# A change to a kernel

A Trainium2 kernel in raw Bass. Each change is traced through the code before it is run; then its result is given, and at the end why.

## The inputs

From the reference program:

~~~python
D_MODEL = 1024
BATCH = 1
SEQ = 256
DEPTH = 2
GRID_W = 64
CTX_LEN = 256
HEAD_DIM = 64
ATT_WIDTH = D_MODEL // 2
ML_WIDTH = D_MODEL // 4
POOL_WIDTH = D_MODEL - ATT_WIDTH - ML_WIDTH
MIX_WIDTH = ATT_WIDTH + ML_WIDTH + POOL_WIDTH
ATT_HEADS = ATT_WIDTH // HEAD_DIM
ATT_KV_HEADS = ATT_HEADS // 4
KV_WIDTH = ATT_KV_HEADS * HEAD_DIM
ML_HEADS = ML_WIDTH // HEAD_DIM
POOL_WINDOWS = (2, 4, 8, 16)
POOL_GROUPS = len(POOL_WINDOWS)
POOL_GROUP_DIM = POOL_WIDTH // POOL_GROUPS
N_GATES = 4 * ML_HEADS
IN_SPLITS = (ATT_WIDTH, KV_WIDTH, KV_WIDTH, ML_WIDTH, ML_WIDTH, ML_WIDTH, ML_WIDTH, N_GATES, POOL_WIDTH)
IN_WIDTH = sum(IN_SPLITS)
IN_OFFSETS = tuple(int(o) for o in np.cumsum(IN_SPLITS)[:-1])
D_FF = -(-8 * D_MODEL // (3 * 256)) * 256
Q_BLOCK = 128
CHUNK = 128
ROPE_THETA = 10000.0
EPS = 1e-6
F32 = jnp.float32
DEPTH_2 = 1
NORM_EPS = 1e-6
D_FF_2 = 2816
ATTN_HEAD_DIM = 64
ATTN_HEADS_PER_GROUP = 4
ATTN_GROUPS = ((128, 1), (512, 4), (2048, 16))
def setup_inputs(seed=0):
    out = dict(first_inputs(seed))
    for name, value in second_inputs(seed + 1).items():
        if name != "x":
            out[name + "_2"] = value
    return out
def setup_inputs(seed=0):
    import zlib
    import numpy as np
    out = dict(_drawn_inputs(seed))
    spreads = {}
    factors = {'q_norm': 8.0,
     'k_norm': 8.0,
     'ml_norm': 7.679,
     'gate_bias_2': 4.885,
     'rwkv_w2_2': 8.0,
     'rwkv_a0_2': 4.299,
     'rwkv_a2_2': 4.651,
     'rwkv_k_k_2': 5.367,
     'rwkv_k_a_2': 3.812,
     'rwkv_ln_w_2': 4.188,
     'rwkv_ln_b_2': 8.0,
     'ffn2_norm_2': 3.095}
    for name, (base, spread) in spreads.items():
        noise = np.random.default_rng([zlib.crc32(name.encode()), seed]).standard_normal(out[name].shape)
        drawn = base * np.exp(spread * noise) if base else spread * noise
        out[name] = jnp.asarray(drawn.astype(out[name].dtype))
    for name, factor in factors.items():
        out[name] = (out[name] * factor).astype(out[name].dtype)
    return out
~~~

## The kernel

This version passes the check below. Parts that the changes do not touch are left out, as marked.

~~~python
from contextlib import ExitStack
import numpy as np
import concourse.bass as bass
from concourse import mybir
F32 = mybir.dt.float32
F32R = mybir.dt.float32r
ALU = mybir.AluOpType
ACT = mybir.ActivationFunctionType
AX = mybir.AxisListType.X
P = 128
D = 1024
KT = D // P
T = 256
TA = 2 * T
# ... lines 15 to 28 left out
UNIT = 2048
# ... lines 30 to 32 left out
AQ, MQ, MO, MK, AK, FM_TILES = 0, 4, 6, 8, 10, 11
# ... lines 34 to 37 left out
def constant_table():
# ... lines 39 to 81 left out
    band = np.zeros((T, 4, T))
    for g, w in enumerate(POOL_WINDOWS):
        lo, hi = np.maximum(t - w // 2, 0), np.minimum(t + w // 2, T)
        s = t[:, None]
        band[:, g] = ((s >= lo) & (s < hi)) / (hi - lo).astype(f32)[None] - (s == t[None])
# ... lines 87 to 95 stand in the diff
    s, t = i[:, None] % CHUNK, np.arange(CHUNK)[None]
    c["gram"] = np.concatenate([s <= t, s < t, s <= t, s < t], 1) * 1.0
    c["eye64"] = (s == t) * 1.0
    lev, levT = [], []
    for l in range(LEVELS):
        b = 1 << l
        low = (s // (2 * b) == t // (2 * b)) & (s % (2 * b) >= b) & (t % (2 * b) < b)
        lev.append(low)
# ... lines 104 to 111 left out
    at, out = 0, {}
# ... lines 113 to 116 left out
CONSTS = constant_table()
COMMON = ("ident", "ones", "blockones", "fold")
BLOCK1 = ("rot1", "cos1", "sin1", "tri0", "tri1", "band", "sel")
BLOCK2 = tuple(k for k in CONSTS if k not in COMMON + BLOCK1)
CONST_AT, COMMON_N = column_map([(k, CONSTS[k].shape[1]) for k in COMMON])
# ... lines 122 to 141 left out
for _l in range(DEPTH):
# ... lines 143 to 153 left out
FM_ORDER = [(MK, True), (MQ, False), (AQ, False), (AQ + 2, False), (AK, True), (MO, False)]
FILL_FROM = 2
# ... lines 156 to 158 left out
    for i, (tile, full) in list(enumerate(FM_ORDER))[FILL_FROM:]:
# ... lines 160 to 180 left out
UNITS, FIRST_OF_KIND = [], {}
# ... lines 182 to 194 left out
for _i in range(ADA_FIRST):
    load_next("ada0", _i)
for _l in range(DEPTH):
    load_all(f"tma{_l}")
    for _i in range(FILL_FROM):
        load_next(f"fm{_l}", _i)
    for _n in range(-1, STEPS):
        for _x, (_p, _i) in enumerate(FILL_UNITS):
# ... lines 203 to 209 left out
        for _i in range(_f):
# ... lines 211 to 214 left out
        for _i in range(len(COLUMNS[f"down{_l}_{_x}"])):
# ... lines 216 to 220 left out
for _n, _, _ in PHASES[[n for n, _, _ in PHASES].index("up2_0"):]:
# ... lines 222 to 224 left out
RAW_UNITS = [u for u, x in enumerate(UNITS) if x[3] == "raw"]
GROUPS, FIRST_GROUP = [], {}
def groups(name, n, banks, act, dve, at=None):
    FIRST_GROUP[name] = len(GROUPS)
    for x in range(n):
        bank = (GROUPS[-1][0] + GROUPS[-1][1]) % 4 if GROUPS else 0
        bank += -bank % banks
        GROUPS.append((bank % 4 if at is None else at[x % len(at)], banks, act, dve))
def ffn_groups(r):
    n = TA if r == 0 else T
    for x, f in enumerate(FFN_PARTS[r]):
        groups(f"up{r}_{x}", f, 2 * n // 512, 1, 1)
        groups(f"down{r}_{x}", KT, 1, 0, 1)
FILL_BANKS = (5, 6)
for _l in range(DEPTH):
# ... lines 240 to 246 stand in the diff
ffn_groups(2)
for _i in range(6):
    groups(f"qk_{_i}", 1, 1, 1 - _i % 2, _i % 2)
FIRST_GROUP["qk"] = FIRST_GROUP["qk_0"]
groups("v", 2, 2, 1, 1)
groups("rkv", 14, 1, 1, 1, (0, 1))
groups("attn_up", 4, 1, 0, 1)
groups("rwkv_out", 4, 1, 0, 1)
groups("w_o", KT, 1, 0, 1)
ffn_groups(3)
ACT_EMPTIED = np.cumsum([g[2] for g in GROUPS]).tolist()
DVE_EMPTIED = np.cumsum([g[3] for g in GROUPS]).tolist()
BEFORE = [max([x for x in range(g) if GROUPS[x][0] < GROUPS[g][0] + GROUPS[g][1] and GROUPS[g][0] < GROUPS[x][0] + GROUPS[x][1]],
              default=None) for g in range(len(GROUPS))]
# ... lines 261 to 266 left out
for _u in SPLIT_UNITS:
    _n, _i = UNITS[_u][:2]
# ... lines 269 to 280 left out
    elif _n[:2] == "fm":
        _l = int(_n[2])
        _end = max(fill_group(_l, x) for x, p in enumerate(FILL[_l]) if p[:2] == ("fm", _i))
    elif _n[:3] == "tmb":
        _l = int(_n[3])
# ... lines 286 to 295 left out
for _s, _u in enumerate(SPLIT_UNITS):
    _n, _i = UNITS[_u][:2]
# ... lines 298 to 311 left out
class Chain:
    def __init__(self, eng, sem):
        self.eng, self.sem, self.n = eng, sem, 0
    def __call__(self, ins):
        ins.then_inc(self.sem, 1)
        self.n += 1
        self.eng.wait_ge(self.sem, self.n)
def build(nc, dram, out):
    ctx = ExitStack()
    with ctx:
        def sb(name, *shape):
            return ctx.enter_context(nc.sbuf_tensor(name, [P, *shape], F32))
        def sem(name):
# ... lines 325 to 330 stand in the diff
        scl = [sb(f"scl{x}", 2, KT, 2) for x in range(DEPTH)]
        eps_col = sb("eps_col", 4)
        late_gain, late_root = sb("late_gain", KT), sb("late_root", KT)
        AREA = 37888
        W_N = W_SLOTS * 2 * UNIT
        FIXED = AREA - 3 * TA - TA - 2 * TA
        PROJ, TM_AT = W_N, W_N + FM_TILES * TA
        H_IN = TM_AT + 4 * TM
        FREE = H_IN + 2 * KT * TA
# ... lines 340 to 346 left out
        assert FREE + 8096 <= AREA - 2 * TA and HIDDEN + 2 * FT * T <= FIXED and FREE2 + 3072 + 1824 <= FIXED
        def over(name, at, shape, dtype=F32R):
            with ExitStack() as room:
                if at:
                    room.enter_context(nc.sbuf_tensor(f"below_{name}", [P, at], F32))
                return room.enter_context(nc.sbuf_tensor(name, [P, *shape], dtype))
# ... lines 353 to 358 stand in the diff
        hidden_both = over("hidden_both", HIDDEN, [max(FFN_PARTS[0]), 2, TA])
        hidden_lat = over("hidden_lat", HIDDEN, [FT, 2, T])
        h_mix = over("h_mix", H_MIX, [KT, 2, T])
        attn = over("attn", ATTN, [2, 2, T])
        y_out = over("y_out", H_MIX, [KT, 2, T])
        merged = over("merged", FREE2, [KT, 2, T])
        work = sb("work", AREA)
        ps = ctx.enter_context(nc.psum_tensor("ps", [P, 8, 512], F32))
        def K(name):
            at, n = CONST_AT[name]
            return const[:, at:at + n]
        def C(name, j=0, n=1, rows=slice(0, P)):
            at, _ = PAR_AT[name]
            return par[rows, at + j:at + j + n]
# ... lines 373 to 383 left out
        proj = work[:, PROJ:TM_AT].rearrange("p (m t) -> p m t", t=TA)
        tm = work[:, TM_AT:H_IN].rearrange("p (k c) -> p k c", c=TM)
        par_in, const_in, first_in, x_in, second_in, lora2_in = (sem(f"{x}_in") for x in ("par", "const", "first", "x", "second", "lora2"))
        loaded = [sem(f"loaded{j}") for j in range(RING)]
        raw_done, unit_done = sem("raw_done"), sem("unit_done")
        w_high, w_low = sem("w_high"), sem("w_low")
        group_done, act_emptied, dve_emptied = sem("group_done"), sem("act_emptied"), sem("dve_emptied")
        chains = {e: sem(f"{e}_chain") for e in ("act", "dve", "pool")}
        stored = sem("stored")
# ... lines 393 to 406 left out
        def raw_unit(eng, x):
            u = RAW_UNITS[x]
            eng.wait_ge(loaded[u % RING], 16 * (u // RING + 1))
            return ring[:, u % RING, :]
        split_upto = {"act": 0, "dve": 0}
        def act_split(act, upto):
            while split_upto["act"] < min(upto, len(SPLIT_UNITS)):
# ... lines 414 to 417 left out
                if HAD[s] is not None:
                    kind, count = RELEASE[HAD[s]]
                    act.wait_ge(group_done if kind == "group" else unit_done, count)
                act.activation(slots[SLOT[s]][:, 0, 0:cols], ring[:, u % RING, 0:cols], ACT.Copy).then_inc(w_high, 1)
                split_upto["act"] += 1
        def dve_split(dve, upto):
            while split_upto["dve"] < min(upto, len(SPLIT_UNITS)):
# ... lines 425 to 428 left out
                dve.tensor_tensor(slots[SLOT[s]][:, 1, 0:cols], ring[:, u % RING, 0:cols], slots[SLOT[s]][:, 0, 0:cols],
                                  ALU.subtract).then_inc(w_low, 1)
# ... lines 431 to 448 left out
        def pe_residual(pe, phase, h, c0, n, kt, norm=None, order=None):
            s0, g0 = FIRST_OF_KIND[phase], FIRST_GROUP[phase]
            order = order or list(range(kt))
            for m in range(KT):
                bank = pe_group(pe, g0 + m)
                for x, k in enumerate(order):
# ... lines 455 to 459 left out
                    if x == kt - 1:
                        mm.then_inc(group_done, 1)
# ... lines 462 to 465 left out
        def dve_residual(dve, phase, c0, n, gates, norm=None):
            s0, g0 = FIRST_OF_KIND[phase], FIRST_GROUP[phase]
            kt = FFN_PARTS[int(phase[4])][int(phase[6])] if phase[:4] == "down" else KT
            for m in range(KT):
                dve_split(dve, s0 + ((m + 1) * kt - 1) // TPU + 1 + AHEAD)
                bank = GROUPS[g0 + m][0]
                dve.wait_ge(group_done, g0 + m + 1)
# ... lines 473 to 485 left out
        def act_residual(act, phase, c0, n, norm=None):
            s0, g0 = FIRST_OF_KIND[phase], FIRST_GROUP[phase]
            kt = FFN_PARTS[int(phase[4])][int(phase[6])] if phase[:4] == "down" else KT
            for m in range(KT):
                act_split(act, s0 + ((m + 1) * kt - 1) // TPU + 1 + AHEAD)
                if norm is not None:
# ... lines 492 to 495 left out
                    if norm in LATE:
                        act.activation(h_lat[:, m, 0, :], xT[:, m, T:TA], ACT.Copy, scale=gain_of(norm, m)).then_inc(h_high, 1)
        norm_sq, norm_add, norm_sum, norm_rt, norm_x = (sem(f"norm_{x}") for x in ("sq", "add", "sum", "rt", "x"))
        h_high, h_low = sem("h_high"), sem("h_low")
        x_ready = sem("x_ready")
# ... lines 501 to 524 left out
        def pe_square_sum(pe, m):
            pe.wait_ge(norm_sq, m + 1)
            pe.matmul(ps[:, 5, :], K("ones"), square[:, square_at(0, m), :], start=(m == 0), stop=(m == KT - 1)).then_inc(norm_sum, 1)
        def pe_square_sums(pe, r):
# ... lines 529 to 532 left out
            pe.matmul(ps[:, 5, 0:n], K("ones"), square[:, square_at(r, KT - 1), 0:n], start=False, stop=True).then_inc(norm_sum, 1)
# ... lines 534 to 545 left out
        def dve_norm(dve, r, dst, scale, low=None, before=None):
# ... lines 547 to 552 left out
            def low_part(m):
                h, shift = low
                for x, (lo, hi) in enumerate(norm_pieces(r)):
                    dve.wait_ge(h_high, H_DONE[r] + m * per + x + 1)
                    src, high, o = dst(m, lo, hi), h[:, m, 0, lo:hi], h[:, m, 1, lo:hi]
# ... lines 558 to 589 left out
        def dve_late_low(dve, norm, m):
            dve.wait_ge(h_high, H_DONE[LATE[norm]] + m + 1)
            dve.scalar_tensor_tensor(out=h_lat[:, m, 1, :], in0=xT[:, m, T:TA], scalar=gain_of(norm, m), in1=h_lat[:, m, 0, :],
                                     op0=ALU.mult, op1=ALU.subtract).then_inc(h_low, 1)
        late_v, late_rt, up_scaled = sem("late_v"), sem("late_rt"), sem("up_scaled")
# ... lines 595 to 629 left out
        h_gated = sem("h_gated")
        def hidden_done(r, x, f):
            return sum(FT for y in range(r)) + sum(FFN_PARTS[r][:x]) + f
        def pe_ffn(pe, r, norm, next_norm):
            hidden, h, n, c0 = ffn_operands(r)
            for x, f in enumerate(FFN_PARTS[r]):
                up = f"up{r}_{x}"
                for i in range(f):
# ... lines 638 to 648 left out
                    mm.then_inc(group_done, 1)
# ... lines 650 to 664 left out
        def act_ffn(act, r, next_norm):
            _, _, n, c0 = ffn_operands(r)
            for x, f in enumerate(FFN_PARTS[r]):
                up = f"up{r}_{x}"
                for i in range(f):
                    g = FIRST_GROUP[up] + i
                    act_split(act, FIRST_OF_KIND[up] + i + 1 + AHEAD)
                    act.wait_ge(group_done, g + 1)
# ... lines 673 to 686 left out
        def dve_ffn(dve, r, gates, next_norm):
            hidden, _, n, c0 = ffn_operands(r)
            for x, f in enumerate(FFN_PARTS[r]):
                up = f"up{r}_{x}"
                for i in range(f):
# ... lines 692 to 694 left out
                    if x and i == 0:
                        dve.wait_ge(group_done, g + 1)
                    if r >= 2:
                        if i == 0:
                            dve_late_root(dve, {2: 4, 3: 7}[r])
                        dve.wait_ge(group_done, g + 1)
# ... lines 701 to 707 left out
                    dve.tensor_tensor(hidden[:, i, 1, :], t, hidden[:, i, 0, :], ALU.subtract).then_inc(h_gated, 1)
# ... lines 709 to 711 left out
        cond_ready, ada_rows, ada_cols = (sem(f"ada_{x}") for x in ("cond", "rows", "cols"))
# ... lines 713 to 720 left out
            mm.then_inc(raw_done, 1)
        def ada_row(x):
            return (stage_buf if x < ADA_UNITS else square)[:, x % 2, 0:ADA_COLS]
# ... lines 724 to 730 stand in the diff
            act.activation(ada_row(x), ps[:, bank, 0:ADA_COLS], ACT.Copy).then_inc(ada_rows, 1)
        def pe_ada(pe):
            pe.wait_ge(cond_ready, 2)
# ... lines 734 to 771 left out
        p_in = [sem(f"p_in{b}") for b in range(2)]
        p_acc, p_taken = sem("p_acc"), sem("p_taken")
# ... lines 774 to 819 left out
        def unit_tokens(layer, full):
            return (0, TA) if full or layer < DEPTH - 1 else (T, T)
        def fm_out(layer, i, m):
            _, n = unit_tokens(layer, FM_ORDER[i][1])
            bank = GROUPS[FIRST_GROUP[f"fm{layer}_{i}"]][0]
            return ps[:, bank + m, 0:n] if n == TA else ps[:, bank, m * n:(m + 1) * n]
        def pe_project(pe, layer):
# ... lines 827 to 839 left out
            mm.then_inc(group_done, 1)
            for i, (tile, full) in enumerate(FM_ORDER[:FILL_FROM]):
                c0, n = unit_tokens(layer, full)
                s = FIRST_OF_KIND[f"fm{layer}"] + i
                pe_group(pe, FIRST_GROUP[f"fm{layer}_{i}"])
                pe_weights(pe, s)
                for m in range(2):
                    for k in range(KT):
                        mm = weight_tile(pe, fm_out(layer, i, m), s, (m * KT + k) * P, P, h_in[:, k, 0, c0:c0 + n],
# ... lines 849 to 851 left out
                mm.then_inc(group_done, 1)
            if layer == DEPTH - 1:
                pe.wait_ge(ml_abs, layer + 1)
                for x in range(EARLY[1] - 1):
                    pe_fill(pe, layer, x)
            pe_gate_columns(pe, layer)
# ... lines 858 to 863 stand in the diff
            eng.wait_ge(group_done, g + 1)
            bank = GROUPS[g][0] + 2 * me
            half = tm[:, 2 * me:2 * me + 2, :]
            copy(half[:, :, MG:AV], ps[:, bank:bank + 2, MG - 4:AV - 4])
            for tt in range(2):
                ins = copy(half[:, tt, MV:MG].rearrange("p (h c) -> p h c", h=4)[:, :, 0:HD],
                           ps[:, bank + tt, 0:4 * HD].rearrange("p (h c) -> p h c", h=4))
            ins.then_inc(mine, 1)
            split(eng, s0 + 2 + (me == 0))
            gate_rows(eng, layer)
# ... lines 874 to 887 stand in the diff
            return FIRST_OF_KIND[f"fm{layer}"] + FILL_FROM + sum(fill_split_step(layer, x) <= step for x in range(len(FILL_UNITS)))
        def pe_fill(pe, layer, x):
            phase, i, m, k0, k1, at, done = FILL[layer][x]
            s, g = FIRST_OF_KIND[f"{phase}{layer}"] + i, fill_group(layer, x)
            bank = GROUPS[g][0]
# ... lines 893 to 895 left out
            for k in range(k0, k1):
                if phase == "fm":
                    c0, n = unit_tokens(layer, FM_ORDER[i][1])
                    mm = weight_tile(pe, ps[:, bank, at:at + n], s, (m * KT + k) * P, P, h_in[:, k, 0, c0:c0 + n],
                                     h_in[:, k, 1, c0:c0 + n], k == 0, k == KT - 1)
                else:
                    tok = slice(m * P, (m + 1) * P)
                    mm = token_tile(pe, ps[:, bank, 0:TMB], s, k % (KT // 2) * TMB, TMB, h_in[:, k, 0, tok], h_in[:, k, 1, tok],
                                    k == 0, k == KT - 1)
            if done:
                mm.then_inc(group_done, 1)
# ... lines 907 to 910 left out
        def act_fill_pieces(act, layer, pieces):
            for x in pieces:
# ... lines 913 to 916 left out
                act.wait_ge(group_done, g + 1)
# ... lines 918 to 931 left out
        qk_ss, qk_rot, qk_r, qk_rt, qk_kb, qk_bc, qk_k = (sem(f"qk_{x}") for x in ("ss", "rot", "r", "rt", "kb", "bc", "k"))
# ... lines 933 to 955 left out
        def pe_qk_tile(pe, layer, step):
# ... lines 957 to 962 left out
            pe.matmul(ps[:, 4, 0:T], rot_gain[x // 4], proj[:, tile, T:TA], start=True, stop=True).then_inc(qk_rot, 1)
# ... lines 964 to 1006 left out
        def dve_keys(dve, layer):
            dve.wait_ge(qk_bc, layer + 1)
            dve.wait_ge(qk_r, 5 * layer + 5)
            dve.tensor_tensor(proj[:, AK, :], proj[:, AK, :], ps[:, 4, :], ALU.mult).then_inc(qk_k, 1)
        at_s, at_max, at_exp, at_p, at_t, at_pt, at_o, at_high, at_out = (
            sem(f"at_{x}") for x in ("scores", "max", "exp", "probs", "turned", "probsT", "o", "high", "out"))
# ... lines 1013 to 1018 left out
        def pe_attention(pe, layer):
# ... lines 1020 to 1023 left out
            for i in range(n + 2):
                if i == 1:
                    pe.wait_ge(pl_low, layer + 1)
                if i < n:
                    if i >= 2:
                        pe.wait_ge(at_exp, base + 2 * i - 2)
                    for x in (2 * i, 2 * i + 1):
                        qt, j, b, nk = units[x]
                        pe.matmul(ps[:, score_bank(x), 0:nk], proj[64 * b:64 * b + 64, AQ + j, qt * P:(qt + 1) * P],
                                  proj[64 * b:64 * b + 64, AK, 0:nk], start=True, stop=True).then_inc(at_s, 1)
# ... lines 1034 to 1059 left out
        def act_attention(act, layer):
            units, base = attention_units(layer), AT_BASE[layer]
            n = len(units)
            for i in range(n + 5):
# ... lines 1064 to 1074 left out
                if 2 <= i < n + 2:
# ... lines 1076 to 1080 left out
                    act.activation(probsT[x % 4][:, 0:nk], ps[:, 6 + x % 2, 0:nk], ACT.Copy).then_inc(at_pt, 1)
                if i >= 5 and units[i - 5][2] == 1:
# ... lines 1083 to 1085 left out
                    act.activation(mix[:, j, 0, qt * P:(qt + 1) * P], ps[:, (x // 2) % 2, 0:P], ACT.Copy).then_inc(at_high, 1)
        def dve_attention(dve, layer):
            units, base = attention_units(layer), AT_BASE[layer]
            n = len(units)
            for i in range(n + 6):
# ... lines 1091 to 1108 left out
                if i >= 6 and units[i - 6][2] == 1:
# ... lines 1110 to 1112 left out
                    dve.tensor_tensor(mix[:, j, 1, qt * P:(qt + 1) * P], ps[:, (x // 2) % 2, 0:P],
                                      mix[:, j, 0, qt * P:(qt + 1) * P], ALU.subtract).then_inc(at_out, 1)
        pl_mean, pl_in, pl_y, pl_high, pl_low = (sem(f"pl_{x}") for x in ("mean", "in", "y", "high", "low"))
# ... lines 1116 to 1149 left out
        def dve_pool_mix(dve, layer):
            c0, n = unit_tokens(layer, False)
            dve.wait_ge(pl_high, layer + 1)
            for g in range(2):
                ins = dve.scalar_tensor_tensor(out=mix[:, 6 + g, 1, c0:c0 + n], in0=ps[:, 5 + g, 0:n],
                                               scalar=C(f"pool_scale{layer}", g), in1=mix[:, 6 + g, 0, c0:c0 + n],
                                               op0=ALU.mult, op1=ALU.subtract)
            ins.then_inc(pl_low, 1)
        ml_t, ml_abs, ml_ln, ml_rows, ml_cols, ml_enm = (
            sem(f"ml_{x}") for x in ("gates_t", "abs", "ln", "rows", "cols", "enm"))
        ml_nb, ml_nbs, ml_s, ml_z, ml_e, ml_ez, ml_p, ml_num, ml_h = (
            sem(f"ml_{x}") for x in ("nb", "nb_sb", "s", "z", "e", "masked", "p", "num", "h"))
        ml_sq, ml_hn, ml_hT = (sem(f"ml_{x}") for x in ("sq", "hn", "hT"))
        ml_cols_taken = sem("ml_cols_taken")
        ma = Area(2 * 2 * UNIT, W_N)
        pbuf = ma(8 * TA).rearrange("p (s d t) -> p s d t", s=4, d=2)
        hsum = pbuf[:, 0].rearrange("p d (t h v) -> p (d t) h v", h=4, v=64)
        vones = tm[:, :, MV:MG].rearrange("p t (h c) -> p t h c", h=4)
        ma = Area(FREE, AREA - 2 * TA)
# ... lines 1169 to 1175 stand in the diff
        qk_sq, qk_scale = ma(TA), ma(40).rearrange("p (m t b) -> p m t b", t=4, b=2)
        rot_gain = [ma(P) for _ in range(2)]
        gated, pooled = nb[:, 0], nb[:, 1]
        probs = [ebuf[:, b, d] for b in range(2) for d in range(2)]
        probsT = [hnum[:, d].rearrange("p t h v -> p (t h v)")[:, b * TA:(b + 1) * TA] for d in range(2) for b in range(2)]
        at_small = proj[:, MK + 1, 0:4 * 64].rearrange("p (k n) -> p k n", k=4)
        key_rows = proj[:, MQ].rearrange("p (r d) -> p r d", d=HD)
# ... lines 1183 to 1202 left out
        def pe_gate_columns(pe, layer):
            pe.wait_ge(ml_rows, layer + 1)
            for k, row in enumerate((ml_pre[:, 0:4:2, :], ml_b)):
                for d in range(2):
                    for tt in range(4):
                        mm = pe.transpose(ps[:, 4, 4 * ((k * 2 + d) * 4 + tt):4 * ((k * 2 + d) * 4 + tt) + 4],
                                          row[:, d, tt * P:(tt + 1) * P], K("ident")[0:4, 0:4])
            mm.then_inc(ml_cols, 1)
        def pe_mlstm(pe, layer):
            c0, _ = unit_tokens(layer, False)
            def running_max(h, d):
                n = 2 * (4 * layer + h) + d
                if h >= 2:
                    pe.wait_ge(qk_r, 5 * layer + 2 * (h - 1))
                if h or d:
# ... lines 1218 to 1224 stand in the diff
                pe.wait_ge(ml_p, 4 * hh + 4)
                if h >= 1:
                    pe.wait_ge(ml_h, hh)
# ... lines 1228 to 1236 left out
            pe.wait_ge(first_in, 16)
# ... lines 1238 to 1240 left out
            for h in range(4):
                hh = 4 * layer + h
                b = 64 * (h % 2)
                for s in range(4):
# ... lines 1245 to 1252 stand in the diff
                    if layer == 0 and step:
                        pe_ada_fold(pe, ADA_FIRST + step - 1)
                    pe_qk_sums_of(pe, layer, step)
# ... lines 1256 to 1269 left out
        def pe_readout(pe, layer):
            pe.wait_ge(ml_hn, layer + 1)
            for tt in ml_tiles(layer):
                for f in range(2):
                    mm = pe.transpose(ps[:, f, tt * P:(tt + 1) * P],
# ... lines 1275 to 1280 stand in the diff
        def act_mlstm(act, layer):
            c0, n = unit_tokens(layer, False)
# ... lines 1283 to 1287 left out
            def take_running_max(h, d):
# ... lines 1289 to 1292 left out
                act.activation(nb[:, h % 2, d, :], ps[:, 4, 0:TA], ACT.Copy).then_inc(ml_nbs, 1)
# ... lines 1294 to 1296 left out
            for h in range(4):
                for s in range(4):
                    for d in range(2):
                        lo, hi = ml_range(s, d, c0)
# ... lines 1301 to 1306 stand in the diff
                    if s in (1, 2) and h < 3:
                        take_running_max(h + 1, s - 1)
                    if step >= 1:
                        act_fill(act, layer, step - 1)
                    act_split(act, fill_upto(layer, step))
            act.wait_ge(act_emptied, ACT_EMPTIED[max(fill_group(layer, x) for x, p in enumerate(FILL[layer])
                                                     if p[0] == "fm" and FM_ORDER[p[1]][0] == MO)])
            act.activation(proj[:, MO:MO + 2, c0:TA], proj[:, MO:MO + 2, c0:TA], ACT.Sigmoid).then_inc(ml_sig, 1)
# ... lines 1315 to 1327 left out
        def act_readout_high(act, layer):
            c0, _ = unit_tokens(layer, False)
            act.wait_ge(ml_mixed, layer + 1)
            act.activation(mix[:, 4:6, 0, c0:TA], gated[:, :, c0:TA], ACT.Copy).then_inc(ml_high, 1)
        ml_hsum, ml_sig, ml_ss, ml_rt, ml_mixed, ml_high = (sem(f"ml_{x}") for x in ("hsum", "sig", "ss", "rt", "mixed", "high"))
        def pool_mlstm(pool, layer):
            c0, _ = unit_tokens(layer, False)
            for h in range(4):
                for s in range(4):
                    for d in range(2):
# ... lines 1338 to 1340 left out
                        if lo <= s * P < hi:
                            diag = ebuf[:, s % 2, d, s * P:(s + 1) * P]
                            pool.tensor_tensor(diag, diag, K(f"tri{d}"), ALU.mult).then_inc(ml_ez, 1)
# ... lines 1344 to 1349 stand in the diff
            link(ins)
            lf, li = ml_pre[:, 1:4:2, :], ml_pre[:, 0:4:2, :]
            dve.scalar_tensor_tensor(out=ml_e1, in0=lf, scalar=-1.0, in1=lf, op0=ALU.mult, op1=ALU.max).then_inc(ml_abs, 1)
            dve_split(dve, FIRST_OF_KIND[f"fm{layer}"] + FILL_FROM + 1)
            dve.wait_ge(ml_ln, layer + 1)
            link(dve.scalar_tensor_tensor(out=lf, in0=lf, scalar=0.0, in1=ml_e1, op0=ALU.min, op1=ALU.subtract))
            z = ml_zero
            B, Dr, M = ml_b, li, ml_max
            def scans(dst, a, b, op):
                dve.tensor_tensor_scan(dst[:, 0, :], a[:, 0, :], b[:, 0, :], 0.0, op, op)
                link(dve.tensor_tensor_scan(dst[:, 1, 0:T][:, ::-1], a[:, 1, 0:T][:, ::-1], b[:, 1, 0:T][:, ::-1], 0.0, op, op))
                link(dve.tensor_tensor_scan(dst[:, 1, T:TA][:, ::-1], a[:, 1, T:TA][:, ::-1], b[:, 1, T:TA][:, ::-1],
                                            dst[:, 1, 0:1], op, op))
# ... lines 1363 to 1370 stand in the diff
            dve.tensor_copy(cols[:, 0].rearrange("p d t h -> p (d t h)"), ps[:, 4, 0:32]).then_inc(ml_cols_taken, 1)
            dve.wait_ge(ml_cols_taken, layer + 1)
            t0 = ml_tiles(layer)[0]
            dve.wait_ge(first_in, 16)
# ... lines 1375 to 1396 left out
            copy = lambda o, i: dve.tensor_copy(o, i)
# ... lines 1398 to 1402 left out
            for n in range(16):
# ... lines 1404 to 1407 left out
                dve.wait_ge(ml_s, m + 1)
                if s == 0 and h >= 1:
                    dve.wait_ge(ml_num, hh)
                for d in range(2):
                    lo, hi = ml_range(s, d, c0)
                    dve.wait_ge(ml_e, 2 * m + d + 1)
                    if lo <= s * P < hi:
                        ez += 1
                        dve.wait_ge(ml_ez, ez)
# ... lines 1417 to 1422 stand in the diff
                dve.wait_ge(ml_p, m + 1)
                if s == 1 and h >= 1:
                    outputs(h - 1)
# ... lines 1426 to 1480 left out
        def two_tiles(pe, phase, i, h, norm=None, late=None):
# ... lines 1482 to 1493 left out
            mm.then_inc(group_done, 1)
        sr_rot, sr_cos, sr_out = (sem(f"sr_{x}") for x in ("rot", "cos", "out"))
        two = lambda v: v.rearrange("p (m t) -> p m t", t=T)
        def pe_qkv(pe):
# ... lines 1498 to 1503 left out
            for c in range(2):
# ... lines 1505 to 1517 left out
                mm.then_inc(group_done, 1)
                if c == 0:
                    pe_rope(pe, 5)
        def qk_emptied(eng, i):
            g = FIRST_GROUP["qk"] + i
            if GROUPS[g][2]:
                eng.wait_ge(act_emptied, ACT_EMPTIED[g])
            else:
                eng.wait_ge(dve_emptied, DVE_EMPTIED[g])
# ... lines 1527 to 1532 left out
        def pool_rope(pool):
            for i in range(6):
# ... lines 1535 to 1537 left out
                pool.tensor_tensor(two(s_cos[i % 2]), qkT[:, 2 * i:2 * i + 2, :],
                                   K("cos2").unsqueeze(1).broadcast_to([P, 2, T]), ALU.mult).then_inc(sr_cos, 1)
# ... lines 1540 to 1545 left out
        def evacuate_qkv(eng, copy, mine, split, me, rope=None):
            for i in range(6):
                g = FIRST_GROUP["qk"] + i
                split(eng, FIRST_OF_KIND["qk"] + i + 1 + AHEAD)
                if GROUPS[g][2 + me]:
                    eng.wait_ge(group_done, g + 1)
                    copy(qkT[:, 2 * i:2 * i + 2, :], ps[:, GROUPS[g][0], :].rearrange("p (m t) -> p m t", t=T)).then_inc(mine, 1)
                if rope and i == 2:
                    eng.wait_ge(second_in, 16)
                if rope and i >= 2:
                    rope(eng, i - 2)
            for c in range(2):
# ... lines 1558 to 1561 left out
                eng.wait_ge(group_done, g + 1)
                copy(vtm[:, me, c * 384:(c + 1) * 384], ps[:, GROUPS[g][0] + me, 0:384]).then_inc(mine, 1)
# ... lines 1564 to 1579 left out
        def act_rkv(act, i):
            g = FIRST_GROUP["rkv"] + i
            n = min(2, R_TILES - RKV_ORDER[i])
            act.wait_ge(group_done, g + 1)
# ... lines 1584 to 1592 left out
        lora_ready = sem("lora_ready")
        S_UNITS = [(qt, hh) for qt in range(2) for hh in range(4)]
        s_max = sem("s_max")
# ... lines 1596 to 1655 left out
        def dve_dilated(dve, step):
            if step < len(S_UNITS):
# ... lines 1658 to 1661 left out
                dve.tensor_tensor(s_masked[:, 0:w], s_scores(w), K(f"see{S_UNITS[step][0]}"), ALU.add).then_inc(s_max, 1)
# ... lines 1663 to 1672 left out
        def dve_dilated_out(dve):
            dve.wait_ge(at_o, SB + len(S_UNITS))
            high, low = (attn[:, :, x, :].rearrange("p m (q t) -> p q m t", q=2) for x in range(2))
            o = ps[:, 3, :].rearrange("p (q m t) -> p q m t", q=2, m=2)
            link(dve.tensor_copy(high, o))
            dve.tensor_tensor(low, o, high, ALU.subtract).then_inc(attn_done, 1)
        attn_done = sem("attn_done")
# ... lines 1680 to 1740 left out
        (rw_kk, rw_ss, rw_mx, rw_rt, rw_lora, rw_sig, rw_ka, rw_log, rw_exp, rw_rk, rw_bon, rw_ops, rw_bonus) = (
            sem(f"rw_{x}") for x in ("kk", "ss", "mx", "rt", "lora", "sig", "ka", "log", "exp", "rk", "bon", "ops", "bonus"))
        (rw_tr, rw_taken, rw_gram, rw_gm, rw_aab, rw_T0, rw_X, rw_P, rw_Pc, rw_U, rw_T, rw_f, rw_fc, rw_z, rw_zc) = (
            sem(f"rw_{x}") for x in ("turned", "taken", "gram", "masked", "aab", "t_0", "x", "p", "p_sb", "tp", "t", "f",
                                     "f_sb", "z", "z_sb"))
        (rs_u, rs_U, rs_s, rs_st, rs_y, gn_y, gn_c, gn_sq, gn_ss, gn_rt, gn_n, gn_gate, gn_t, gn_out, gn_high, gn_done) = (
            sem(f"rs_{x}") for x in ("u", "u_sb", "s", "state", "y", "y_sb", "centred", "sq", "ss", "rt", "normed", "gate",
                                     "turned", "out", "high", "done"))
        gate_taken = sem("gate_taken")
# ... lines 1750 to 1782 left out
        def pe_lengths(pe, g):
# ... lines 1784 to 1787 left out
            pe.matmul(ps[:, 2, :], K("blockones"), flat(e_rn), start=True, stop=True).then_inc(rw_ss, 1)
        def pe_lora(pe, g, x):
# ... lines 1790 to 1793 left out
            rows = slice(64 * x, 64 * x + 64)
# ... lines 1795 to 1798 left out
        def pe_bonus(pe, g):
            pe.wait_ge(rw_rk, g + 1)
            pe.wait_ge(rw_sig, 2 * g + 2)
            pe.matmul(ps[:, 2, :], K("blockones"), flat(e_rn), start=True, stop=True).then_inc(rw_bon, 1)
        def pe_turn(pe, g):
# ... lines 1804 to 1814 left out
            for tt in range(2):
                if tt:
                    pe.wait_ge(rw_taken, 4 * g + 3)
                for q in range(4 * tt, 4 * tt + 4):
# ... lines 1819 to 1821 left out
                    for p in range(2):
                        c = 2 * tt + p
                        rows = slice(64 * p, 64 * p + 64)
# ... lines 1825 to 1840 left out
        def pe_level_p(pe, g, l):
# ... lines 1842 to 1844 left out
            for half in range(2):
# ... lines 1846 to 1848 left out
                for q in range(4 * half, 4 * half + 4):
                    for p in range(2):
                        rows = slice(64 * p, 64 * p + 64)
# ... lines 1852 to 1854 left out
        def pe_level_u(pe, g, l):
            if l == 0:
                pe.wait_ge(rw_taken, 4 * g + 4)
            for half in range(2):
                n = (g * (LEVELS - 1) + l) * 2 + half
                pe.wait_ge(rw_Pc, n + 1)
                for q in range(4 * half, 4 * half + 4):
                    o = (q % 4) * 128
                    for p in range(2):
                        rows = slice(64 * p, 64 * p + 64)
# ... lines 1865 to 1870 left out
        def pe_values(pe, g):
            if g:
                pe.wait_ge(gn_out, g)
            for q in range(8):
                for p in range(2):
                    rows = slice(64 * p, 64 * p + 64)
# ... lines 1877 to 1879 left out
        def pe_solved(pe, g):
            pe.wait_ge(rw_T, (g + 1) * (LEVELS - 1) * 2)
            for q in range(8):
                tt, j, hb = unit_of(q)
                for p in range(2):
                    rows = slice(64 * p, 64 * p + 64)
# ... lines 1886 to 1889 left out
            for q in range(8):
                for p in range(2):
                    rows = slice(64 * p, 64 * p + 64)
# ... lines 1893 to 1895 left out
        def pe_scan_step(pe, g, c):
            tt, p = c // 2, c % 2
            rows = slice(64 * p, 64 * p + 64)
# ... lines 1899 to 2010 left out
        def act_turned(act, g):
            for x, (bank, dst) in enumerate(((4, g_at), (5, g_bh), (2, g_v), (7, g_kh))):
                act.wait_ge(rw_tr, 4 * g + x + 1)
                act.activation(dst, ps[:, bank, :].rearrange("p (q d) -> p q d", d=HD), ACT.Copy).then_inc(rw_taken, 1)
        def act_level(act, g, l):
            for half in range(2):
                n = (g * (LEVELS - 1) + l) * 2 + half
                act.wait_ge(rw_P, n + 1)
                act.activation(g_P[:, 4 * half:4 * half + 4, :], by_unit(ps[:, 4 + half, 0:256], 4), ACT.Copy).then_inc(rw_Pc, 1)
        def act_values(act, g):
            act.wait_ge(rw_f, g + 1)
            act.activation(g_F, by_unit(ps[:, 0, :], 8), ACT.Copy).then_inc(rw_fc, 1)
# ... lines 2023 to 2034 left out
        def act_output(act, g):
            act.wait_ge(gn_out, g + 1)
            act.activation(y_out[:, 2 * g:2 * g + 2, 0, :], y_now, ACT.Copy).then_inc(gn_high, 1)
# ... lines 2038 to 2091 left out
        def dve_logs(dve, g):
# ... lines 2093 to 2095 left out
            dve.tensor_tensor(chunks(e_le), chunks(e_ls)[:, :, CHUNK - 1:CHUNK].broadcast_to([P, 8, CHUNK]), chunks(e_ls),
                              ALU.subtract).then_inc(rw_log, 1)
# ... lines 2098 to 2124 left out
        def dve_masks(dve, g):
# ... lines 2126 to 2140 left out
            dve.tensor_tensor(g_T[:, :, 1, :], g_T[:, :, 1, :], all8(K("eye64")), ALU.add).then_inc(rw_T0, 1)
# ... lines 2142 to 2162 left out
        def dve_scan_values(dve, g, c):
            tt, p = c // 2, c % 2
            rows = slice(64 * p, 64 * p + 64)
# ... lines 2166 to 2198 left out
        def dve_output_low(dve, g):
            high, low = (y_out[:, 2 * g:2 * g + 2, x, :] for x in range(2))
            dve.wait_ge(gn_high, g + 1)
            dve.tensor_tensor(low, y_now, high, ALU.subtract).then_inc(gn_done, 1)
# ... lines 2203 to 2279 left out
        mg_sum, mg_high, mg_low = (sem(f"mg_{x}") for x in ("sum", "high", "low"))
# ... lines 2281 to 2470 left out
    return np.concatenate([tiles(x, w.shape[1]) for x in (w[:D // 2], w[D // 2:])], 0)
def layout(i):
# ... lines 2473 to 2475 left out
    for l in range(DEPTH):
# ... lines 2477 to 2481 left out
        fm = tiles(np.concatenate([mk, mq, aq, ak, np.zeros_like(ak), mo], 1), P)
# ... lines 2483 to 2506 left out
    def put(name, v, rows=slice(0, P)):
        at, n = PAR_AT[name]
# ... lines 2509 to 2547 left out
~~~

## The check

Each version is built for the chip and then run in the instruction-level simulator with its race detector on. The run must end, and the outputs must be finite and agree with the reference within bounds. A version can fail by a data race, a semaphore race, a deadlock, NaN or inf, wrong values, a read of memory that it has not written, or a refusal by the build. The simulator fills memory that was never written with NaN and refuses most reads of bytes that still belong to an earlier tile.

## Change 1, to the kernel above

~~~diff
--- before.py
+++ after.py
@@ -87,9 +87,9 @@
     c["band"] = band.reshape(2, P, 4, T).transpose(1, 0, 2, 3).reshape(P, -1)
     sel = np.zeros((P, 4, P))
     for h in range(4):
-        sel[h, h] = 1
+        sel[h, h] = sel[32 + h, h] = 1
     c["sel"] = sel.reshape(P, -1)
-    fold = np.zeros((P, 2))
+    fold = np.zeros((P, 8))
     for j in range(4):
         fold[32 * j, 0] = fold[32 * j + 1, 1] = 1
     c["fold"] = fold
@@ -240,7 +240,7 @@
     groups(f"tma{_l}", 1, 4, 1, 1)
     for _i, (_tile, _full) in enumerate(FM_ORDER[:FILL_FROM]):
         _banks = 2 * (TA if _full else tokens_of(_l)) // 512
-        groups(f"fm{_l}_{_i}", 1, _banks, int(_banks == 2), 1)
+        groups(f"fm{_l}_{_i}", 1, _banks, 1, 1)
     groups(f"fill{_l}", sum(p[-1] for p in FILL[_l]), 1, 1, 0, FILL_BANKS)
     groups(f"out{_l}", KT, 1, 0, 1)
     ffn_groups(_l)
@@ -325,6 +325,9 @@
             return ctx.enter_context(nc.semaphore(name))
         xT = sb("xT", KT, TA)
         ring = sb("ring", RING, UNIT)
+        with ExitStack() as room:
+            room.enter_context(nc.sbuf_tensor("below_sel", [P, CONST_AT["sel"][0]], F32))
+            sel = room.enter_context(nc.sbuf_tensor("sel", [P, 4, P], F32R))
         const = sb("const", CONST_N)
         par = sb("par", PAR_N)
         mod = [sb(f"mod{x}", 48, 2) for x in range(DEPTH)]
@@ -353,6 +356,9 @@
         REST = FREE2 + 3 * D
         slots = [over(f"W{x}", x * 2 * UNIT if x < W_SLOTS else REST, [2, UNIT]) for x in range(W_SLOTS + 1)]
         h_in = over("h_in", H_IN, [KT, 2, TA])
+        proj_part = over("proj_part", PROJ, [FM_TILES, TA])
+        ml_part = over("ml_part", 2 * 2 * UNIT + 4 * TA, [2, 2, TA])
+        ml_neg = over("ml_neg", FREE + 12 * TA, [2, TA])
         mix = over("mix", H_IN, [KT, 2, TA])
         h_both = over("h_both", H_FFN, [KT, 2, TA])
         h_lat = over("h_lat", H_FFN, [KT, 2, T])
@@ -724,7 +730,7 @@
         def ada_fold(pe, x, i):
             for m in range(2):
                 at = ADA_FOLD + 4 * i + 2 * m
-                mm = pe.matmul(ps[:, 7, at:at + 2], ada_row(x)[:, m * P:(m + 1) * P], K("fold"), start=True, stop=True)
+                mm = pe.matmul(ps[:, 7, at:at + 2], ada_row(x)[:, m * P:(m + 1) * P], K("fold")[:, 0:2], start=True, stop=True)
             return mm
         def take_ada(act, x, bank):
             act.wait_ge(raw_done, x + 1)
@@ -858,6 +864,22 @@
             last = FIRST_GROUP[f"fill{layer}"] - 1
             pe.wait_ge(act_emptied, ACT_EMPTIED[last])
             pe.wait_ge(dve_emptied, DVE_EMPTIED[last])
+        mq_high, mq_low = sem("mq_high"), sem("mq_low")
+        by_segment = lambda v: v.rearrange("p (s t) -> p s t", t=T)
+        def beside(tile, c0, n):
+            return ml_part[:, int(tile == MK), c0 // T:(c0 + n) // T, 0:T]
+        def act_second_heads(act, layer):
+            act.wait_ge(ml_s, 16 * layer + 8)
+            for tile, full in FM_ORDER[:FILL_FROM]:
+                c0, n = unit_tokens(layer, full)
+                act.activation(beside(tile, c0, n), by_segment(proj[:, tile + 1, c0:c0 + n]), ACT.Copy).then_inc(mq_high, 1)
+        def dve_second_heads(dve, layer):
+            for i, (tile, full) in enumerate(FM_ORDER[:FILL_FROM]):
+                c0, n = unit_tokens(layer, full)
+                dve.wait_ge(mq_high, 4 * layer + 2 + i + 1)
+                ins = dve.tensor_tensor(by_segment(proj_part[:, tile + 1, c0:c0 + n]), by_segment(proj[:, tile + 1, c0:c0 + n]),
+                                        beside(tile, c0, n), ALU.subtract)
+            ins.then_inc(mq_low, 1)
         def evacuate_project(eng, copy, mine, split, layer, me, gate_rows):
             s0, g = FIRST_OF_KIND[f"fm{layer}"], FIRST_GROUP[f"tma{layer}"]
             split(eng, s0 + 1)
@@ -874,14 +896,14 @@
             for i, (tile, full) in enumerate(FM_ORDER[:FILL_FROM]):
                 c0, n = unit_tokens(layer, full)
                 g = FIRST_GROUP[f"fm{layer}_{i}"]
-                if GROUPS[g][1] == 2:
+                high = proj_part[:, tile, c0:c0 + n]
+                if me == 0:
                     eng.wait_ge(group_done, g + 1)
-                    copy(proj[:, tile + me, c0:c0 + n], fm_out(layer, i, me)).then_inc(mine, 1)
-                elif GROUPS[g][2 + me]:
-                    eng.wait_ge(group_done, g + 1)
-                    for m in range(2):
-                        ins = copy(proj[:, tile + m, c0:c0 + n], fm_out(layer, i, m))
-                    ins.then_inc(mine, 1)
+                    eng.activation(high, fm_out(layer, i, 0), ACT.Copy).then_inc(mq_high, 1)
+                    copy(proj[:, tile + 1, c0:c0 + n], fm_out(layer, i, 1)).then_inc(mine, 1)
+                else:
+                    eng.wait_ge(mq_high, 4 * layer + i + 1)
+                    eng.tensor_tensor(beside(tile, c0, n), by_segment(fm_out(layer, i, 0)), by_segment(high), ALU.subtract).then_inc(mine, 1)
             if me == 0:
                 split(eng, s0 + 4)
         def fill_upto(layer, step):
@@ -1169,7 +1191,7 @@
         nb = ma(2 * 2 * TA).rearrange("p (b d t) -> p b d t", b=2, d=2)
         ebuf = ma(4 * TA).rearrange("p (b d t) -> p b d t", b=2, d=2)
         hnum = ma(4 * TA).rearrange("p (d t h v) -> p d t h v", d=2, h=4, v=64)
-        ml_neg = ma(2 * TA)[0:4].rearrange("p (d t) -> p d t", d=2)
+        ml_neg_rows = ma(2 * TA)[0:32]
         cols = ma(64).rearrange("p (k d t h) -> p k d t h", k=2, d=2, t=4)
         hden = ma(3 * 2 * 4).rearrange("p (k d t) -> p k d t", k=3, d=2)
         hss = ma(2 * 16).rearrange("p (k n) -> p k n", k=2)
@@ -1218,7 +1240,7 @@
                     pe.wait_ge(ml_nbs, n)
                 else:
                     pe.wait_ge(ml_cols_taken, layer + 1)
-                pe.matmul(ps[:, 4, 0:TA], K("sel")[0:4, h * P:(h + 1) * P], ml_neg[:, d, :], start=True, stop=True)\
+                pe.matmul(ps[:, 4, 0:TA], sel[0:36, h, :], ml_neg[0:36, d, :], start=True, stop=True)\
                     .then_inc(ml_nb, 1)
             def sums(h):
                 hh = 4 * layer + h
@@ -1245,8 +1267,15 @@
                     n = 4 * hh + s
                     if n >= 2 + 16 * layer:
                         pe.wait_ge(ml_p, n - 1)
-                    pe.matmul(ps[:, n % 2, c0:TA], proj[b:b + 64, MK + h // 2, s * P:(s + 1) * P],
-                              proj[b:b + 64, MQ + h // 2, c0:TA], start=True, stop=True).then_inc(ml_s, 1)
+                    if (h, s) == (2, 0):
+                        pe.wait_ge(mq_low, layer + 1)
+                    o, rows = by_segment(ps[:, n % 2, c0:TA]), slice(b, b + 64)
+                    k = [proj_part[rows, MK + h // 2, s * P:(s + 1) * P], beside(MK, s // 2 * T, T)[rows, 0, s % 2 * P:(s % 2 + 1) * P]]
+                    q = [by_segment(proj_part[rows, MQ + h // 2, c0:TA]), beside(MQ, c0, TA - c0)[rows]]
+                    high, low = (0, 1) if h < 2 else (1, 0)
+                    pe.matmul(o, k[high], q[high], start=True, stop=False)
+                    pe.matmul(o, k[high], q[low], start=False, stop=False)
+                    pe.matmul(o, k[low], q[high], start=False, stop=True).then_inc(ml_s, 1)
                     if s in (1, 2) and h < 3:
                         running_max(h + 1, s - 1)
                     step = 4 * h + s
@@ -1275,6 +1304,9 @@
                                       hsum[:, tt, 2 * f:2 * f + 2, :].rearrange("p h v -> p (h v)"), K("ident"))
             mm.then_inc(ml_hT, 1)
         def act_gate_rows(act, layer):
+            if layer == 0:
+                act.wait_ge(first_in, 16)
+                act.activation(sel[0:36], K("sel")[0:36].rearrange("p (h c) -> p h c", h=4), ACT.Copy)
             act.wait_ge(ml_abs, layer + 1)
             alink(act.activation(ml_e1, ml_e1, ACT.Exp, scale=-1.0))
             act.activation(ml_e1, ml_e1, ACT.Ln, bias=1.0).then_inc(ml_ln, 1)
@@ -1301,6 +1333,8 @@
                         m = 8 * (4 * layer + h) + 2 * s + d
                         act.wait_ge(ml_z, m + 1)
                         act.activation(ebuf[:, s % 2, d, lo:hi], ebuf[:, s % 2, d, lo:hi], ACT.Exp).then_inc(ml_e, 1)
+                    if (h, s) == (2, 0):
+                        act_second_heads(act, layer)
                     step = 4 * h + s
                     if layer == 0 and step >= 1:
                         take_ada(act, ADA_FIRST + step - 1, 7)
@@ -1344,6 +1378,7 @@
         def dve_gate_rows(dve, layer):
             dve.memset(vones[:, :, :, 64:65], 1.0)
             dve.memset(ml_zero, 0.0)
+            dve.memset(ml_neg_rows, 0.0)
             dve.wait_ge(ml_t, layer + 1)
             for ty in range(4):
                 ins = dve.tensor_scalar(ml_pre[:, ty, :], ps[0:4, 4 + ty, :], C(f"b_gates{layer}", ty, 1, slice(0, 4)), None, ALU.add)
@@ -1363,8 +1398,10 @@
             scans(B, lf, z.unsqueeze(1).broadcast_to([4, 2, TA]), ALU.add)
             link(dve.tensor_tensor(Dr, li, B, ALU.subtract))
             scans(M, Dr, Dr, ALU.max)
-            dve.tensor_scalar(ml_neg, M, -1.0, None, ALU.mult)
+            dve.tensor_scalar(ml_neg[0:4], M, -1.0, None, ALU.mult)
             dve.tensor_tensor(B, B, M, ALU.add).then_inc(ml_rows, 1)
+            dve.wait_ge(ml_rows, layer + 1)
+            dve.scalar_tensor_tensor(out=ml_neg[32:36], in0=M, scalar=-1.0, in1=ml_neg[0:4], op0=ALU.mult, op1=ALU.subtract)
         def dve_mlstm(dve, layer):
             c0, _ = unit_tokens(layer, False)
             dve.wait_ge(ml_enm, layer + 1)
@@ -1417,6 +1454,8 @@
                     ins = dve.scalar_tensor_tensor(out=pbuf[:, s, d, lo:hi], in0=ps[:, m % 2, lo:hi], scalar=0.125,
                                                    in1=ebuf[:, s % 2, d, lo:hi], op0=ALU.mult, op1=ALU.mult)
                 ins.then_inc(ml_p, 1)
+                if n == 7:
+                    dve_second_heads(dve, layer)
                 if n in QK_STEPS:
                     dve_qk_tile(dve, layer, n)
                 dve_split(dve, fill_upto(layer, n))
~~~

### Trace

1. Hunks in order.
   - `sel` gains ones at rows 32..35; `fold` widens from 2 to 8 columns.
   - The `fm` groups are emptied by both engines, for one or two banks.
   - New aliases: `sel` over `const`; `proj_part`, `ml_part`, `ml_neg` over `work`.
   - `ada_fold` takes `K("fold")[:, 0:2]`.
   - New semaphores `mq_high`, `mq_low` and helpers for second heads.
   - `evacuate_project` makes a high part on ACT and a low part on DVE.
   - `ml_neg` becomes F32R with a zero-filled 32-row view.
   - The running max contracts 36 rows.
   - Scores become three matmuls into bank `n % 2`.
   - ACT converts `sel`; ACT at (2,0) and DVE at n = 7 run the second heads.
   - DVE memsets and writes `ml_neg[32:36]`.

2. Aliased addresses. Does `ml_neg` match its view? After `ma = Area(FREE, ...)` come `nb` 4·TA, `ebuf` 4·TA and `hnum` 4·TA, so `ml_neg_rows` starts at FREE + 12·TA, the offset given to `over`. `sel` is placed above a `below_sel` of `CONST_AT["sel"][0]` columns, then released, and `const` takes the same base. ACT converts 0/1 values in place, exactly. The shown use of `fold` is cut to two columns.

3. Running max. `ml_neg[0:4]` holds the rounded -M. The next DVE instruction increments `ml_rows`, DVE waits `layer + 1`, then writes `ml_neg[32:36]` as -M minus that high part. Its two SBUF inputs start in quadrant 0. Rows 4..31 are zeroed by the memset before the first `link`, so all 36 contracted rows are written. Does PE see rows 32..35? Its first read waits `ml_cols_taken`, incremented by a later DVE instruction; the Trainium skill states strict FIFO for VectorE and ScalarE queues. The ACT write of `sel` precedes the one incrementing `ml_ln`, which DVE awaits before `ml_rows`. That path is ordered.

4. Does `ml_part` collide with `pbuf`? It starts 4·TA into the same area, so `ml_part[:, a, seg, 0:T]` is `pbuf[:, 2 + a, seg, 0:T]`. Key tiles s = 2, 3 cover tokens 256..511; the scans take the 0:T segment before T:TA in both directions, so only queries from T on need those keys. `ml_range` itself is left out. The same bytes also lie in the third 4096-column weight slot (8192 + 2048 to 12288). Whether that slot is idle while `evacuate_project` writes depends on omitted lines assigning `SLOT`.

5. `mq_high` counts. Per layer ACT adds 2 in `evacuate_project` and 2 in `act_second_heads`, hence the factor 4. DVE waits 4l+1, 4l+2, then 4l+3, 4l+4. One producer, exact thresholds.

6. Second heads, layer 0. PE issues n = 0..7 and `ml_s` reaches 8. ACT at (2,0) waits 8, so the old `beside` bytes are no longer read; it copies `proj[:, tile + 1]` as the high part. DVE after n = 7 subtracts into `proj_part[:, tile + 1]` and increments `mq_low`; PE at (2,0) waits 1. Could this cycle? ACT first waits `ml_z` for step 8, 17 and 18. The producer of `ml_z` is left out; a lookahead of one step would supply it before the DVE wait, and no cycle is visible in printed lines. PE's `ml_p` wait at n = 8 is 7, already met.

7. Score operands. For h < 2 high is `proj_part`, low is `beside`; for h ≥ 2 they swap, matching step 6. Layer 0 gives outputs [128, 2, 256] against moving [64, 2, 256]; layer 1 gives one segment, index 1:2. `start=True` only on the first of three consecutive matmuls into the bank, and the increment rides the last. PE's wait on the last `fm` group for both emptied counters covers the first parts, since each engine increments after its write.

8. Evacuation in layer 0. Both groups have 2·512/512 = 2 banks. ACT reads bank b for the high part, increments `mq_high`, then reads bank b + 1. DVE wakes and reads bank b. Different banks, so no clash.

9. Evacuation in layer 1. MK is full: two banks again. MQ has `unit_tokens(1, False)` = (256, 256), so `_banks` is 2·256/512 = 1 and `fm_out` returns `ps[:, bank, m * n:(m + 1) * n]`: m = 0 is columns 0..255, m = 1 is columns 256..511 of the same bank. The old code took the `elif` with `int(_banks == 2)` = 0, so DVE alone emptied it. Now ACT runs
   `eng.activation(high, fm_out(layer, i, 0), ACT.Copy).then_inc(mq_high, 1)`
   and then `copy(proj[:, tile + 1, c0:c0 + n], fm_out(layer, i, 1))`. DVE waits `mq_high` ≥ 4 + 1 + 1 = 6 and reads `fm_out(layer, i, 0)`.
   Is anything ordering the ACT copy of columns 256..511 against the DVE read of columns 0..255? The only wait is on the earlier activation. ACT's copy increments `act_emptied`, for which DVE does not wait here. Once the sixth increment fires, both start, in all four quadrants of one bank. The Trainium skill's PSUM page says any two engines on one bank × quadrant at once collide, reads against reads and disjoint columns included, with no arbitration.

10. Could DVE be late enough always to miss the copy? Its preceding work is the MK subtraction, which waits for `mq_high` 5; nothing forces it past the MQ copy, so the pair is unordered. Whether the checker counts two reads is the remaining doubt; the bytes themselves are only read.

11. Other reads in the change: the scores keep banks 0 and 1 alternating under the unchanged `ml_p` waits, and the running max stays in bank 4 under `ml_nbs` and `ml_cols_taken`. Nothing further stands out.

12. Weighing. Values and counters look consistent, and space grows only by 6 constant columns. The fault met first is in layer 1's MQ group: ACT and DVE read one PSUM bank with no wait between them. The slot question in step 4 and the `ml_z` producer stay open on omitted lines. The forecast is a PSUM bank conflict reported as a data race, with moderate confidence because both accesses are reads.

Verdict before the run: it fails with a data race (chance of passing: 42 in 100).

### Result

The version read memory that it had not written, or went out of bounds.

~~~text
RuntimeError: Attempt to read data for sbuf tensor ml_neg (id: 33) accessed memory that's potentially conflicting with
  - work (line 323, 
~~~

## Trying a fix

The message, cut after `work (line 323, `, refuses a read through `ml_neg` of bytes still held for `work`; 33 is the id of `ml_neg`. `ml_neg_rows` is a view of `work` at the address of `ml_neg`. `dve.memset(ml_neg_rows, 0.0)` writes rows 0..31 under `work`. Later DVE writes only `ml_neg[0:4]` and `ml_neg[32:36]` under `ml_neg`. PE reads `ml_neg[0:36, d, :]`, so rows 4..31, 28 of 36, hold zeros but belong to the wrong tensor. The added memset and wider read set it off. A repair that keeps this read has to write those rows through `ml_neg`. A DVE copy there gives the matmul an F32R write without needing an F32R memset. `sel`, `proj_part` and `ml_part` are written under the names by which the printed matmuls read them.

~~~diff
--- before.py
+++ after.py
@@ -1379,5 +1379,6 @@
             dve.memset(vones[:, :, :, 64:65], 1.0)
             dve.memset(ml_zero, 0.0)
-            dve.memset(ml_neg_rows, 0.0)
+            link(dve.memset(ml_neg_rows, 0.0))
+            dve.tensor_copy(ml_neg[0:32], ml_neg_rows.rearrange("p (d t) -> p d t", d=2))
             dve.wait_ge(ml_t, layer + 1)
             for ty in range(4):
~~~

The copy gives rows 0..31 to `ml_neg` before DVE replaces rows 0..3 and writes rows 32..35, so all 36 rows are read under one name. The link orders memset before copy, later links order copy before replacement, and no space is added. The extra link only shifts DVE's own chain count. Faults hidden so far may show: layer 1's shared PSUM bank, the early writes over the third weight slot, or the numerical bounds. Passing is somewhat likelier than not. Chance of passing: 66 in 100.

The patched version failed with a data race.

~~~text
PsumBankConflict: PSUM bank conflict (core 0): DVE READ(ps) and the earlier Activation READ(ps) both use PSUM bank 2, partitions 0-31, and nothing orders them: the earlier instruction is Activation instruction #354 and engine DVE is only synchronized with Activation instructions through #353. Two engines may not access one 2048-byte PSUM bank within the same 32-partition quadrant at the same time, reads included and whether or not their bytes overlap (here partitions 0-127 on Activation and 0-127 on DVE): the bank is one single-ported RAM per partition and the hardware does not arbitrate. On trn2 the NEFF runs to completion and NRT reports TRAINIUM_NC_ERROR_TYPE_PSUM_COLLISION (NRT_EXEC_COMPLETED_WITH_ERR, code 1004), a colliding read can return corrupted data and a colliding Activation or DVE write is mostly dropped; measured for every pairing of a PE write, an Activation read or write and a DVE read or write in one block, clean across quadrants and across banks. Order the two with a semaphore wait, or put them on different banks. (neuron-cc's scheduler fences such pairs, in a pass 
~~~

### A second try, on top of the first

The first fault is gone and another that it hid now shows: the refusal over `ml_neg` no longer appears. The message, cut near its end, names reads by DVE and by Activation instruction #354 in bank 2, with DVE synchronized only through #353. As step 9 found, this fits layer 1's MQ group: `_banks` is 2·256/512 = 1, and both halves share a bank. The numbers then likely mean that #353 is the activation raising `mq_high` and #354 the copy of columns 256..511. The split of emptying set it off. DVE must also wait for the copy, whose increment of `act_emptied` is counted by `ACT_EMPTIED[g]`. Waiting there keeps ACT's order and counts, whereas swapping ACT's reads would raise `act_emptied` before its last one.

~~~diff
--- before.py
+++ after.py
@@ -904,4 +904,6 @@
                 else:
                     eng.wait_ge(mq_high, 4 * layer + i + 1)
+                    if GROUPS[g][1] == 1:
+                        eng.wait_ge(act_emptied, ACT_EMPTIED[g])
                     eng.tensor_tensor(beside(tile, c0, n), by_segment(fm_out(layer, i, 0)), by_segment(high), ALU.subtract).then_inc(mine, 1)
             if me == 0:
~~~

The copy increments `act_emptied` on completion, and `ACT_EMPTIED[g]` includes that group, so DVE's read follows both ACT reads of the bank. Groups of two banks keep their order. No printed ACT line between the two reads waits for DVE, so the new wait closes no visible cycle. Later increments come from ACT in order and cannot falsify the count. The early writes over the third weight slot and the numerical bounds remain the main risks. Chance of passing: 77 in 100.

The patched version passed the check.

The pass confirms both hunks together: neither the `ml_neg` refusal nor the bank conflict returns, and the patched version was not run on a chip. The wait cures the conflict and gives up the overlap of DVE's subtraction with ACT's copy in layer 1's MQ group. That ACT's `mine` is `act_emptied`, that `link` is DVE's `Chain` and that `Area` hands out views of `work` rest on left-out lines. The first hunk only quiets the check, at the cost of a DVE copy. Its forecast "only shifts DVE's own chain count" omits the wait that `link` adds.

## Why change 1 failed

The rule for the first fault comes from the message and the stated check: most reads through one tensor are refused where the bytes still belong to another. Before the change `ml_neg` was itself a view of `work`, written and read under one name. By the code, a chip would read the same zeros, already ordered through `ml_cols_taken`: for this fault only the checker objects (not run on a chip).

The rule for the second comes from the Trainium skill's PSUM page and the second run: two engines may not access one bank and quadrant at once, reads included. Before the change `int(_banks == 2)` left a one-bank group to DVE alone, and in two-bank groups each engine read its own bank. On a chip this fault could end the run with an error and return wrong data.

The trace in hindsight. Step 3 went wrong: "Rows 4..31 are zeroed by the memset before the first `link`, so all 36 contracted rows are written." That holds for the bytes, but not for the check: the step did not ask through which tensor they were written. Step 11's "Nothing further stands out" passed over the same read. Step 2 compared only the offset, FREE + 12·TA, which indeed matches. The printed names pointed to the fault: `ml_neg_rows` comes from `ma`, an area of `work`, while the matmul operand comes from `over`.

Steps 9 and 10 hold: the second run reported the bank conflict that they describe, and two reads do count. Step 12 was wrong only about the order, calling it the fault met first. The verdict's data race was real, but the refusal over `ml_neg` hid it in the first run.

To carry over. When a change lays a new tensor over an existing buffer, list for the bytes of each read through it which tensor name performed the last write; under this checker, for most reads a fill made through the old buffer's view does not count, even at the same address. When two engines access PSUM, reads included, check that the accesses lie in different banks or different 32-partition quadrants, or order them.
